# A change to a kernel

A Trainium2 kernel in Tile. Each change is traced through the code before it is run; then its result is given, and at the end why.

## The inputs

From the reference program:

~~~python
D_MODEL = 1024
BATCH = 1
SEQ = 1024
DEPTH = 1
MEM_LEN = 256
CHUNK = 128
SG_GROUPS = 8
SG_GROUP_DIM = 64
SG_WIDTH = SG_GROUPS * SG_GROUP_DIM
MLA_HEADS = 8
MLA_NOPE = 64
MLA_ROPE = 32
MLA_V = 64
MLA_QK = MLA_NOPE + MLA_ROPE
MLA_Q_RANK = 384
MLA_KV_RANK = 256
MLA_WIDTH = MLA_HEADS * MLA_V
MEM_HEADS = 4
MEM_HEAD_DIM = 128
MEM_WIDTH = MEM_HEADS * MEM_HEAD_DIM
N_BRANCH = 3
D_FF = 2816
ROPE_BASE = 10000.0
EPS = 1e-6
Q_BLOCK = 128
NEG = -1e30
COL_U = 0
COL_V = COL_U + SG_WIDTH
COL_CQ = COL_V + SG_WIDTH
COL_CKV = COL_CQ + MLA_Q_RANK
COL_KR = COL_CKV + MLA_KV_RANK
COL_QM = COL_KR + MLA_ROPE
COL_GATE = COL_QM + MEM_WIDTH
IN_COLS = COL_GATE + N_BRANCH * D_MODEL
kernel_name = "hybrid_gated_sgu_mla_memxattn_macaron"
_drawn_inputs = setup_inputs
def setup_inputs(seed: int = 0) -> dict:
    key = jax.random.key(seed)
    ks = iter(jax.random.split(key, 40))
    def nrm(shape, scale):
        return jax.random.normal(next(ks), shape, jnp.float32) * scale
    def gain(n):
        return 1.0 + nrm((DEPTH, n), 0.05)
    L = DEPTH
    d = D_MODEL
    x = nrm((BATCH, SEQ, d), 1.0)
    mem = nrm((BATCH, MEM_LEN, d), 1.0)
    offset = jax.random.randint(next(ks), (BATCH, 1), 0, 1024, dtype=jnp.int32)
    positions = offset + jnp.arange(SEQ, dtype=jnp.int32)[None, :]
    return {
        "x": x,
        "mem": mem,
        "positions": positions,
        "ffn1_norm": gain(d),
        "ffn1_w_gu": nrm((L, d, 2 * D_FF), d ** -0.5),
        "ffn1_w_down": nrm((L, D_FF, d), D_FF ** -0.5),
        "mix_norm": gain(d),
        "w_in": nrm((L, d, IN_COLS), d ** -0.5),
        "b_gate": nrm((L, N_BRANCH * d), 0.02),
        "sg_ln_g": gain(SG_WIDTH),
        "sg_ln_b": nrm((L, SG_WIDTH), 0.02),
        "sg_w": nrm((L, SG_GROUPS, CHUNK, CHUNK), 0.5 * CHUNK ** -0.5),
        "sg_b": 1.0 + nrm((L, SG_GROUPS, CHUNK), 0.1),
        "mla_cq_norm": gain(MLA_Q_RANK),
        "mla_w_uq": nrm((L, MLA_Q_RANK, MLA_HEADS * MLA_QK), MLA_Q_RANK ** -0.5),
        "mla_ckv_norm": gain(MLA_KV_RANK),
        "mla_w_ukv": nrm((L, MLA_KV_RANK, MLA_HEADS * (MLA_NOPE + MLA_V)), MLA_KV_RANK ** -0.5),
        "mla_q_norm": gain(MLA_QK),
        "mla_k_norm": gain(MLA_QK),
        "mem_norm": gain(d),
        "mem_w_kv": nrm((L, d, 2 * MEM_WIDTH), d ** -0.5),
        "mem_q_norm": gain(MEM_HEAD_DIM),
        "mem_k_norm": gain(MEM_HEAD_DIM),
        "w_branch_a": nrm((L, SG_WIDTH, d), SG_WIDTH ** -0.5),
        "w_branch_b": nrm((L, MLA_WIDTH, d), MLA_WIDTH ** -0.5),
        "w_branch_c": nrm((L, MEM_WIDTH, d), MEM_WIDTH ** -0.5),
        "w_out": nrm((L, d, d), d ** -0.5),
        "ffn2_norm": gain(d),
        "ffn2_w_gu": nrm((L, d, 2 * D_FF), d ** -0.5),
        "ffn2_w_down": nrm((L, D_FF, d), D_FF ** -0.5),
    }
def setup_inputs(seed=0):
    import zlib
    import numpy as np
    out = dict(_drawn_inputs(seed))
    spreads = {}
    factors = {'ffn1_norm': 2.752,
     'b_gate': 8.0,
     'sg_ln_g': 53.845,
     'sg_ln_b': 200.0,
     'mla_cq_norm': 8.0,
     'mla_ckv_norm': 8.0,
     'mla_q_norm': 8.0,
     'mla_k_norm': 8.0,
     'mem_norm': 8.0,
     'mem_q_norm': 8.0,
     'mem_k_norm': 8.0,
     'ffn2_norm': 3.354,
     'sg_b': 8.0}
    for name, (base, spread) in spreads.items():
        noise = np.random.default_rng([zlib.crc32(name.encode()), seed]).standard_normal(out[name].shape)
        drawn = base * np.exp(spread * noise) if base else spread * noise
        out[name] = __import__('jax').numpy.asarray(drawn.astype(out[name].dtype))
    for name, factor in factors.items():
        out[name] = (out[name] * factor).astype(out[name].dtype)
    return out
~~~

## The kernel

This version passes the check below. Parts that the changes do not touch are left out, as marked.

~~~python
from contextlib import ExitStack
from itertools import chain
import concourse.bass as bass
import concourse.tile as tile
from concourse import mybir
from concourse._compat import with_exitstack
from concourse.masks import make_identity
F32 = mybir.dt.float32
F32R = mybir.dt.float32r
BF16 = mybir.dt.bfloat16
I32 = mybir.dt.int32
ACT = mybir.ActivationFunctionType
ALU = mybir.AluOpType
AXX = mybir.AxisListType.X
P = 128
D = 1024
S = 1024
DT = D // P
NT = S // P
# ... lines 20 to 23 left out
H = 8
NOPE = 64
ROPE = 32
QK = NOPE + ROPE
VD = 64
QR = 384
KVR = 256
MH = 4
# ... lines 32 to 37 left out
QM = U + SGW // P
CQ = QM + MH
CKV = CQ + QR // P
KR = CKV + KVR // P
UNITS = (KR + 1) // 2
MEM_AT = 8
TIE = 0
class Kernel:
    def __init__(self, ctx, tc, a, out):
        self.tc, self.nc, self.a, self.out, self.last = tc, tc.nc, a, out, None
# ... lines 48 to 50 left out
        self.hp = pool("hp", 16)
# ... lines 52 to 54 left out
        self.ps = pool("ps", 1, space=bass.MemoryType.PSUM)
        self.dram = pool("dram", 1, space=bass.MemoryType.DRAM)
    def h4(self, dt=F32):
        return self.hp.tile([P, 2, 512], dt, name="h4", tag="h", bufs=16)
# ... lines 59 to 61 left out
    def x4(self, dt=F32):
        return self.xp.tile([P, 2, 512], dt, name="x4", tag="x", bufs=10)
    def split_pair(self, room=None):
        return tuple((room or self.x4)(F32R).rearrange("p a w -> p (a w)") for _ in range(2))
    def raw(self, dt=F32):
        return self.wp.tile([P, D], dt, name="raw", tag="raw", bufs=3)
    def wide(self, tag, dt=F32R):
        return self.wp.tile([P, D], dt, name=tag, tag=tag, bufs=5)
    def row(self):
        return self.tp.tile([P, 512], F32, name="t", tag="t", bufs=6)
    def fetch(self, src, rooms=()):
        n, width = src.shape[1:]
        per, rooms = D // width, list(rooms)
        for k0 in range(0, n, per):
            m = min(per, n - k0)
            raw = rooms.pop(0)().rearrange("p a w -> p (a w)") if rooms else self.raw()
            raw = raw[:, :m * width]
            self.nc.sync.dma_start(raw, src[:, k0:k0 + m, :].rearrange("p k w -> p (k w)"))
            yield m, width, raw
    def load(self, src, tiles=None, **kw):
        return self.convert(self.fetch(src), tiles, **kw)
    def convert(self, fetched, tiles=None, pool=(), copy=None):
        out, at = [], 0
        for m, width, raw in fetched:
            hi, lo = tiles() if tiles else (self.wide("whi"), self.wide("wlo"))
# ... lines 87 to 94 left out
    def single(self):
        return self.pm.tile([P, 512], F32, name="one", tag="one", bufs=4)
    def banks(self, name):
        return self.tc.tile_pool(name=name, bufs=1, space=bass.MemoryType.PSUM)
    def bank(self):
        return self.ps.tile([P, 512], F32, name="bank", tag="b", bufs=4)
    def split(self, hi, lo, src, eng=None, copy=None):
        (copy or self.nc.scalar.copy)(hi, src)
        return (eng or self.nc.vector).tensor_tensor(lo, src, hi.bitcast(F32), op=ALU.subtract)
    def split_gain(self, hi, lo, src, g, late=False):
        i = self.nc.scalar.activation(hi, src, ACT.Copy, scale=g)
        if late:
            self.after(i, self.last)
        self.nc.vector.scalar_tensor_tensor(
            lo, in0=src, scalar=g, in1=hi.bitcast(F32), op0=ALU.mult, op1=ALU.subtract
        )
# ... lines 111 to 114 left out
        self.last = mmul(out, s[1], m[0], start=False, stop=last, **kw)
# ... lines 116 to 124 left out
        for _ in range(3):
# ... lines 126 to 145 left out
    def rms(self, ss, n, width):
        return self.drain(self.rms_steps(ss, n, width))
# ... lines 148 to 157 left out
        self.ones = const.tile([P, 1], F32, name="ones")
# ... lines 159 to 200 left out
        half = ROPE // 2
# ... lines 202 to 209 left out
        room = [self.row().rearrange("p (k t f) -> p k t f", k=4, t=NT) for _ in range(2)]
# ... lines 211 to 270 left out
        half = ROPE // 2
        c1, s2, c2, s1 = tabs
# ... lines 273 to 278 left out
        eng.tensor_tensor(r[0], x1, c1, op=ALU.mult)
        eng.tensor_tensor(r[1], x2, s2, op=ALU.mult)
        eng.tensor_tensor(r[2], x2, c2, op=ALU.mult)
        eng.tensor_tensor(r[3], x1, s1, op=ALU.mult)
        eng.tensor_tensor(o1, r[0], r[1], op=ALU.subtract)
        eng.tensor_tensor(o2, r[2], r[3], op=ALU.add)
    def norm_feed(self, acc, x, w, eng=None, late=False):
# ... lines 286 to 291 left out
        (eng or self.nc.vector).tensor_tensor(acc, acc, sq, op=ALU.add)
        return acc
    def token_sums(self, acc, late=False, bank=None):
# ... lines 295 to 302 left out
    def norm_scale(self, r, late=False, bank=None):
        n = r.shape[-1]
        b = (bank or self.bank)()
        for t in range(n):
            i = self.nc.tensor.transpose(
                b[:, t * P:(t + 1) * P], r[:, t:t + 1].to_broadcast([P, P]), self.ident)
            if late and t == 0:
                self.after(i, self.last)
        return b[:, :n * P]
# ... lines 312 to 320 left out
    def norm_put(self, hi, lo, x, g, scale, eng=None):
        self.split(hi, lo, self.norm_rows(x, g, scale), eng)
    def to_feature(self, dst, srcs, gain=None):
# ... lines 324 to 334 left out
        raw = self.raw()
# ... lines 336 to 353 left out
        acc = [None] * 2
# ... lines 355 to 358 left out
        acc = [None] * 2
# ... lines 360 to 363 left out
    def qkv(self, cq, ckv, krs, krr, eps, rc, aside):
        nc, a, tc = self.nc, self.a, self.tc
        half = ROPE // 2
        wq = self.load(a["mla_w_uq"])
        wk = [self.load(a["mla_w_ukv"][g]) for g in range(2)]
        T = 2
# ... lines 370 to 454 left out
    def branches(self, br, yt, sink, halves, rooms=(), first=3):
        nc, a, w, rooms = self.nc, self.a, {}, list(rooms)
# ... lines 457 to 485 left out
        st = self.small.tile([P, 2, 6], F32, name="bn", tag="bn")
# ... lines 487 to 516 left out
        yt, st = [], {}
# ... lines 518 to 565 left out
        nc.vector.tensor_tensor(x, x, r.unsqueeze(2).to_broadcast([P, nh, MD]), op=ALU.mult)
# ... lines 567 to 569 left out
            x = [p.tile([P, D], F32, name=f"{n}_{y}") for y in ("hi", "lo")]
# ... lines 571 to 616 left out
            def turn(i):
                pt = [tuple(self.wide(n).rearrange("p (h q) -> p h q", h=MH) for n in ("whi", "wlo")) for _ in range(2)]
                for k, pr in enumerate(st[i]):
                    for m in range(2):
                        self.to_feature4(
                            tuple(t[:, :, k * P:(k + 1) * P] for t in pt[m]),
                            [pr[:, hh, m * P:(m + 1) * P] for hh in range(MH)])
                st[i] = pt
# ... lines 625 to 661 left out
    def attention(self, vv, before):
        nc, tc = self.nc, self.tc
        scale = QK ** -0.5
        yt, st, qkt, ysum, inv = [], {}, {}, {}, {}
        with tc.tile_pool(name="att", bufs=1) as p:
# ... lines 667 to 719 left out
            def turn(h, j):
                prs, out = st[h, j], []
                for c in range(j + 1):
                    if c % 2 == 0:
                        hi, lo = (self.wide(n).rearrange("p (c q) -> p c q", c=2) for n in ("whi", "wlo"))
                    b = self.bank()
                    order = (2 * c + 1, 2 * c)
                    for s, kk in enumerate(order):
                        for t in range(2):
                            if kk <= 2 * j + t:
                                at = (2 * s + t) * P
                                nc.tensor.transpose(b[:, at:at + P], prs[t][:, kk * P:(kk + 1) * P], self.ident)
                    dst = hi[:, c % 2], lo[:, c % 2]
# ... lines 733 to 739 left out
            def value(h, j):
# ... lines 741 to 747 left out
                rows, other = slice(own, own + VD), slice(VD - own, 2 * VD - own)
# ... lines 749 to 792 left out
        self.pair = {}
# ... lines 794 to 835 left out
    def branch_b(self, yb, mc, w4):
# ... lines 837 to 839 left out
        rooms = iter([self.x4, self.x4, self.raw, self.raw, self.raw, self.h4, self.h4, self.x4])
        rooms2 = iter([w4, w4, w4, self.x4])
        t2, diff = {}, {}
        def put(room, src, j, *names):
            hi, lo = room(F32R), room(F32R)
            self.split(hi, lo, src)
            for i, n in enumerate(names):
                op[n][j] = hi[:, i], lo[:, i]
        def step(j):
            raw = self.wide("wlo", F32)
# ... lines 850 to 852 left out
            hi, lo = self.wide("whi"), self.wide("wlo")
# ... lines 854 to 872 left out
            def first():
                if j % 2 == 0:
                    t2[j // 2] = [next(rooms2)(F32R) for _ in range(2)]
                diff[j], v = self.row(), nc.vector
                v.tensor_tensor(s[1][:, 0], s[1][:, 0], s[0][:, 0], op=ALU.subtract)
                v.tensor_tensor(diff[j], s[1][:, 1], s[1][:, 0], op=ALU.subtract)
                op["t2"][j] = tuple(x[:, j % 2] for x in t2[j // 2])
                self.split(*op["t2"][j], diff[j])
            def second():
                t = diff.pop(j).unsqueeze(1).to_broadcast([P, 2, 512])
                nc.vector.tensor_tensor(s[0], s[0], t, op=ALU.subtract)
                put(self.h4, s[0], j, "t3", "t4")
# ... lines 885 to 892 left out
    def project(self, operands, norm, sink, ffn, load):
# ... lines 894 to 899 left out
        def weights(n, q):
            split = n not in ("s1", "s4")
            raw = [(stage.pop(0) if stage else self.raw)()] if split else [self.wide(x, F32) for x in ("whi", "wlo")]
# ... lines 903 to 911 left out
            if split:
                hi, lo = self.wide("whi"), self.wide("wlo")
                self.split(hi, lo, raw[0])
            else:
                hi, lo = (x.bitcast(F32R) for x in raw)
            two = [x.rearrange("p (c w) -> p c w", c=2) for x in (hi, lo)]
            ws[n, 2 * q], ws[n, 2 * q + 1] = ([x[:, i] for x in two] for i in range(2))
        def product(out, n, u, t, first=False, mid=None):
            while todo and (u % 2 == 0 and todo[0] in ahead[n, u // 2] or (n, u) not in ws):
                weights(*todo.pop(0))
            w = ws.pop((n, u))
            for j in range(4):
                self.mm3(
                    out, tuple(x[:, j * P:(j + 1) * P] for x in w), op[t][j],
                    first and j == 0, j == 3, skip_group_check=True)
                if j == 1 and mid:
                    mid()
        v = nc.vector
        t = norm.t.t
        def add(half, c, b, last=False):
            x = norm.x(half, c)
            v.tensor_tensor(x, x, b, op=ALU.add)
            if last:
                norm.feed(half, c)
                sink(half, c)
        def scale(c):
# ... lines 938 to 943 left out
        def cast(name, p, x):
            hi, lo = (self.h4(F32R) for _ in range(2))
# ... lines 946 to 988 left out
        def close():
# ... lines 990 to 1018 left out
            lo = cast("b22", 0, t[0, 2])
# ... lines 1020 to 1023 left out
            lo = cast("b22", 1, t[0, 3])
# ... lines 1025 to 1028 left out
            lo = cast("t3", 0, t[0, 0])
            times(1)
            lo2 = cast("t3", 1, t[0, 1])
# ... lines 1032 to 1034 left out
            lo()
# ... lines 1036 to 1047 left out
        return close
    def store(self, rows, half, c):
        cols = slice(half * 512, half * 512 + 512)
        n = 1 if half == 1 and c >= DT - 2 else 2
        if n == 1 or c % 2:
            self.nc.sync.dma_start(
                self.out[c - n + 1:c + 1, :, cols].rearrange("c p t -> p c t"),
                rows.t[half, c // 2][:, c % 2 - n + 1:c % 2 + 1])
    def store_end(self, rows, c, e):
        cols = slice(512 + e.start, 512 + e.stop)
        self.nc.sync.dma_start(self.out[c, :, cols], rows(1, c)[:, e])
    def run(self):
        nc, tc, a = self.nc, self.tc, self.a
        x1d, x2d = (self.dram.tile([2, DT // 2, P, 2, 512], F32, name=n) for n in ("x1d", "x2d"))
        def from_input(rows, half, p):
            cols = slice(half * 512, half * 512 + 512)
            nc.sync.dma_start(
                rows.take(half, p), a["x"][2 * p:2 * p + 2, :, cols].rearrange("c p t -> p c t"))
        def keep(dst, rows, half, c):
            if c % 2:
                nc.sync.dma_start(dst[half, c // 2], rows.t[half, c // 2])
        with tc.tile_pool(name="f1", bufs=1) as fp, self.banks("f1ps") as self.pm:
            self.constants()
# ... lines 1071 to 1077 stand in the diff
            next(late)
            rows = Rows(self)
            norm = OpNorm(self, rows, lambda: self.g_mix)
            gates = Gates(self, a["w_in"], fp, norm)
            r0 = self.const.tile([P, 4], F32, name="r0")
            first = norm.first()
            first[1] = lambda: (nc.vector.tensor_copy(r0, norm.r[0]), norm.turn(0))
            def sink(half, c):
                norm.feed(half, c)
                keep(x1d, rows, half, c)
            ffn.down(
                rows, lambda half, p: from_input(rows, half, p), sink,
                gates.schedule(first), late)
            gates.run(x1d, r0)
            self.z = self.sig = gates.z
            self.zparts = gates.parts
        with self.banks("mixps") as self.pm:
            y = self.mixer(norm)
        with tc.tile_pool(name="f2", bufs=1) as fp, self.banks("f2ps") as self.pm:
            rows = Rows(self)
            norm = OpNorm(self, rows, lambda: self.g_ffn2)
            ffn = SwiGLU(self, a["ffn2_w_gu"], a["ffn2_w_down"], fp, norm, 2)
            op = self.branch_b(*y, ffn.w4)
            close = self.project(
                op, norm, lambda half, c: keep(x2d, norm.t, half, c), ffn,
                lambda half, p: nc.sync.dma_start(rows.take(half, p), x1d[half, p]))
            E = mybir.EngineType
            with tc.manual_schedule(engines={E.PE, E.DVE, E.Activation}):
                w = close()
                t1 = [ffn.w4] * 3 + [self.x4]
                ffn.units(
                    (0, 1), w, extra=2, kinds=(self.single, self.single, self.bank, self.bank, self.bank),
                    late=1, turn=3, rooms=lambda dt: t1.pop(0)(dt),
                    opening=[(0, "b22"), (1, "b22"), (0, "t3"), (1, "t3"), (2, "b22"), (2, "t3")])
            ffn.spill(0, self.x4)
            ffn.up(3)
            rows = Rows(self)
            ffn.down(
                rows, lambda half, p: nc.sync.dma_start(rows.take(half, p), x2d[half, p]),
                lambda half, c: self.store(rows, half, c), final=[slice(0, 256), slice(256, 512)])
# ... lines 1118 to 1125 left out
class OpNorm:
    def __init__(self, k, rows, gain, scaled=False):
        self.k, self.x, self.t, self.gain, self.scaled = k, rows, rows, gain, scaled
        self.acc, self.r, self.s, self.op = {}, {}, {}, {}
    def feed(self, half, c, eng=None):
        self.acc[half] = self.k.norm_feed(self.acc.get(half), self.x(half, c), 512, eng)
    def sums(self, half):
        k = self.k
        self.r[half] = k.rms(k.token_sums(self.acc.pop(half), late=k.last is not None), 4, D)
    def turn(self, half):
        k = self.k
        self.s[half] = k.norm_scale(self.r[half], late=k.last is not None)
    def norm(self, half, p):
        t, s, v = self.t.t[half, p], self.s[half], self.k.nc.vector
        if self.scaled:
            v.tensor_tensor(t, t, s.unsqueeze(1).to_broadcast([P, 2, 512]), op=ALU.mult)
            return t
        for k in range(2):
            c = 2 * p + k
            v.scalar_tensor_tensor(
                t[:, k], in0=t[:, k], scalar=self.gain()[:, c:c + 1], in1=s, op0=ALU.mult, op1=ALU.mult)
        return t
    def put(self, name, p, src, room=None):
        k = self.k
        hi, lo = ((room or k.h4)(F32R) for _ in range(2))
        k.split(hi, lo, src)
        self.op.setdefault(name, {})[p] = (hi, lo)
    def first(self):
        return [lambda: self.sums(0), lambda: self.turn(0), lambda: self.part(0), lambda: self.part(1)]
    def part(self, p):
        for piece in self.pieces(p):
            piece()
    def pieces(self, p):
        t, v = self.t.t, self.k.nc.vector
        def rows():
            self.norm(0, 2 + p)
            self.norm(0, p)
        def low():
            v.tensor_tensor(t[0, p], t[0, 2 + p], t[0, p], op=ALU.subtract)
            self.put("t3", p, t[0, p])
        return rows, lambda: self.put("b22", p, t[0, 2 + p]), low
    def t2(self, p):
        t = self.t.t[1, p]
        self.k.nc.vector.tensor_tensor(t, self.t.t[0, p], t, op=ALU.add)
        return t
    def t1(self, p):
        t = self.t.t[0, 2 + p]
        self.k.nc.vector.tensor_tensor(t, t, self.t.t[1, p], op=ALU.subtract)
        return t
    def t4(self, p):
        t = self.t.t[1, 2 + p]
        self.k.nc.vector.tensor_tensor(t, t, self.t.t[1, p], op=ALU.subtract)
        return t
# ... lines 1179 to 1185 stand in the diff
        return self.k.raw(dt).rearrange("p (a w) -> p a w", a=2)
    def fetch(self, f, rooms=None):
        t = [room() for room in rooms or [self.k.x4] * 4]
        for p in range(2):
            self.nc.sync.dma_start(t[p], self.w[f][:, 2 * p:2 * p + 2])
        self.quad[f] = t
    def sums(self, f):
        (a1, a2, sa, sb), v = self.quad[f], self.nc.vector
        a11, a12, a22, a21 = a1[:, 0], a1[:, 1], a2[:, 0], a2[:, 1]
        s2, s1, s3, s4 = sa[:, 0], sa[:, 1], sb[:, 0], sb[:, 1]
        if f in self.summed:
            return
        self.summed.add(f)
        i = v.tensor_tensor(s3, a11, a21, op=ALU.subtract)
        if self.mark is not None:
            self.k.after(i, self.mark)
        v.tensor_tensor(s2, a22, s3, op=ALU.subtract)
        v.tensor_tensor(s4, a12, s2, op=ALU.subtract)
# ... lines 1204 to 1214 stand in the diff
    def product(self, out, w, name, op, first=True, mid=None):
        for j in range(4):
            m = tuple(x[:, j % 2] for x in self.norm.op[op][j // 2])
            s = tuple(x[:, j * P:(j + 1) * P] for x in w[name])
            self.k.mm3(out, s, m, first and j == 0, j == 3, skip_group_check=True)
            if j == 1 and mid:
# ... lines 1221 to 1226 stand in the diff
        pass
    def unit(self, f, after=False, begun=None, w=None):
        k, nc = self.k, self.nc
        if begun is None:
            self.sums(f)
            w = w or {}
            for p in "astl":
                if not (p == "a" and "a11" in w or p == "s" and "s2" in w):
                    w |= self.weights(f, p)
            del self.quad[f]
            a, x, y = (k.single(), k.single(), k.bank()) if after else (k.bank(), k.single(), k.single())
        else:
            x0, y, w, kind = begun
            a, x = kind(), kind()
            w |= self.weights(f, "l")
# ... lines 1242 to 1248 stand in the diff
        self.mark = self.add(v1, p1, x)
        self.product(a, w, "a12", "b21", False)
        self.emit(f, 0, 1, None, a)
        self.product(x, w, "s1", "t1", False)
        v2 = k.row()
        self.add(v2, p1, x)
        if begun is None:
            self.flush()
            self.product(y, w, "s3", "t3")
# ... lines 1258 to 1264 stand in the diff
            self.product(y, w, "a22", "t4", False)
            self.emit(f, 0, 0, v2, x0)
        self.emit(f, 1, 1, v1, y)
    def units(self, fs, w=(), extra=None, kinds=None, late=0, turn=1, rooms=None, then=None, opening=None):
        k, nc, norm = self.k, self.nc, self.norm
        w = dict(w)
        kf, kg, kh, ka, kz = kinds or (k.single, k.bank, None, k.single, k.bank)
        kinds = dict(zip((*fs, extra), (kf, kg, kh)))
        x, y, a, z, p1, v1 = ({} for _ in range(6))
        f, g = fs
        us = (*fs, extra) if extra is not None else fs
        for u in us:
            if u not in w:
                self.sums(u)
                w[u] = self.weights(u, "t")
        def weigh(u, part):
            w[u] |= self.weights(u, part)
        n = 0
        for u in us:
            x[u], y[u] = (kinds[u]() for _ in range(2))
        for i, name in opening or [(i, name) for i in range(len(us)) for name in ("t3", "b22")]:
            u = us[i]
            out, s = (y[u], "s3") if name == "t3" else (x[u], "s4")
            self.product(out, w[u], s, name, mid=(lambda: norm.turn(1)) if opening and n == turn else None)
            if n == late and 1 not in norm.r:
                norm.sums(1)
                weigh(f, "a")
                weigh(g, "a")
            if n == turn and not opening:
                norm.turn(1)
            n += 1
        def put(name, src, rooms=None):
            for p in range(2):
                norm.put(name, p, src[p], rooms)
        b11 = [norm.norm(1, p) for p in range(2)]
        norm.put("b11", 0, b11[0])
        if "a11" not in w[f]:
            weigh(f, "a")
        norm.put("b11", 1, b11[1])
        if "a11" not in w[g]:
            weigh(g, "a")
        b21 = [norm.norm(1, 2 + p) for p in range(2)]
# ... lines 1307 to 1310 left out
        def keep(u):
            p1[u] = k.row()
            nc.scalar.copy(p1[u], a[u])
        t2 = [norm.t2(p) for p in range(2)]
# ... lines 1315 to 1317 left out
        t1 = [norm.t1(0)]
# ... lines 1319 to 1331 left out
        t4 = []
# ... lines 1333 to 1340 left out
        for p, u in enumerate(fs):
            v2 = p1[u]
# ... lines 1343 to 1365 left out
class Gates(Seven):
    def __init__(self, k, w, pool, norm):
        super().__init__(k, w, pool, norm)
        self.z = [k.dram.tile([P, 2, 512], F32, name=f"gate{i}") for i in range(2 * UNITS)]
        split = [*range(QM, CQ)]
        self.parts = {n: tuple(k.dram.tile([P, 2, 512], F32, name=f"{x}{n}") for x in ("zhi", "zlo")) for n in split}
        self.o, self.sums_todo, self.later, self.bank = {}, [], [], None
    def schedule(self, first):
        x4, h4, raw = self.k.x4, self.k.h4, self.raw
        sums, turn = first[:2]
# ... lines 1376 to 1381 left out
    def memory(self, rooms):
# ... lines 1383 to 1386 left out
        acc = None
# ... lines 1388 to 1391 left out
        for d in range(DT):
            if d % 2 == 0:
                x = raws[d // 4][:, d % 4:d % 4 + 2]
                acc = k.norm_feed(acc, x.rearrange("p d m -> p (d m)"), 512)
# ... lines 1396 to 1406 left out
    def memory_out(self, ks, vs, acc):
# ... lines 1408 to 1419 left out
        def turn():
            t = [k.wide(y) for y in ("whi", "wlo")]
            for h in range(0, MH, 2):
                k.to_feature(
                    tuple(y[:, h * ML:(h + 2) * ML] for y in t),
                    [x[:, c, h + i] for i in range(2) for c in range(2)], k.mk_g)
            for i in range(2):
                nc.sync.dma_start(k.mkv["mk"][i], t[i].bitcast(F32))
        self.later += [lambda: None] * 3 + [turn]
    def out_sums(self, u, rooms):
        k, nc = self.k, self.nc
        a1, a2, sa, sb = (t() for t in rooms)
        nc.sync.dma_start(a1.rearrange("p a w -> p (a w)"), k.a["w_out"][u].rearrange("p k w -> p (k w)"))
        nc.sync.dma_start(a2.rearrange("p a w -> p (a w)"), k.a["w_out"][u + 4].rearrange("p k w -> p (k w)"))
        a11, a12, a21, a22 = a1[:, 0], a1[:, 1], a2[:, 0], a2[:, 1]
        s2, s3, s1, s4 = sa[:, 0], sa[:, 1], sb[:, 0], sb[:, 1]
        g = nc.gpsimd.tensor_tensor
        g(s3, a21, a11, op=ALU.subtract)
        g(s2, a22, s3, op=ALU.add)
        g(s4, a12, s2, op=ALU.subtract)
        g(s1, a21, a22, op=ALU.add)
# ... lines 1441 to 1445 left out
    def square_sums(self, n, half, d):
# ... lines 1447 to 1452 left out
        def go():
            for t in range(4 * half, 4 * half + 4):
                at = t * MH + n - QM
# ... lines 1456 to 1465 left out
    def begin(self, f, i, half, row, ps, into=None):
# ... lines 1467 to 1473 left out
        if row is not None:
            self.add(d, row, ps)
            ps = d
# ... lines 1477 to 1497 left out
    def run(self, x1d, r0):
        k, norm, x4, w4 = self.k, self.norm, self.k.x4, self.w4
        last = UNITS - 1
# ... lines 1501 to 1506 left out
        E = mybir.EngineType
        with k.tc.manual_schedule(engines={E.PE, E.DVE, E.Activation}):
            self.units((0, 1), extra=2, kinds=(k.bank, k.single, k.single, k.bank, k.bank), late=1, turn=2)
        with k.tc.manual_schedule(engines={E.PE}):
            for f in range(3, last + 1):
                self.fetch(f, [x4, w4, x4, w4] if (last - f) % 2 else [x4] * 4)
                if f == last:
                    more = k.fetch(k.a["w_v"], [x4, x4])
                    k.w_v = chain([next(more) for _ in range(2)], more)
                    for p in range(2):
                        norm.t.t[0, p] = w4()
                        self.nc.sync.dma_start(norm.t.t[0, p], x1d[0, p])
                    norm.s[0] = k.norm_scale(r0)
# ... lines 1520 to 1522 left out
                turn = [x4, w4, x4, w4], [x4] * 4
                if MEM_AT > f >= MEM_AT - 4:
                    self.out_sums(f - MEM_AT + 4, turn[(last - f + 1) % 2])
                if f == MEM_AT:
                    self.memory(turn[(last - f) % 2] + turn[(last - f + 1) % 2])
                if 2 * f >= CQ and self.bank is not None:
                    self.flush()
                    nc = self.nc
                    nc.vector.tensor_copy(k.zsums, self.bank[:, :NT * MH])
                    self.bank = None
            for p in range(2):
                norm.put("b12", p, norm.t.t[0, p])
class SwiGLU(Seven):
    KT = FT // 2
    def __init__(self, k, w_gu, w_down, pool, norm, n):
        super().__init__(k, w_gu, pool, norm)
        self.w_down, self.hid, self.sg = w_down, {}, {}
        self.td = {
            i: k.dram.tile([P, self.KT, 512], F32, name=f"td{i}_{n}")
            for i in ("b11", "b21", "b22", "t1", "t2", "t3", "t4")}
    def hidden(self, f):
        if f not in self.hid:
            self.hid[f] = self.raw()
        return self.hid[f]
    def gate(self, f, col, sg):
        h = self.hid[f][:, col]
        self.nc.vector.tensor_tensor(h, h, sg, op=ALU.mult)
# ... lines 1550 to 1557 stand in the diff
            def end():
                silu(c, c)
                self.gate(f, 1, c)
            return end
        else:
            self.add(self.hidden(f)[:, 1 - half], row, ps)
            if half == 1:
                return lambda: self.gate(f, 0, self.sg.pop(f))
# ... lines 1566 to 1668 stand in the diff
        ta, tb = (room or self.raw)(), self.w4()
        b11, b12, b21, b22 = h1[:, 1], h1[:, 0], h2[:, 1], h2[:, 0]
        eng = nc.vector if j < 2 else nc.gpsimd
        sub = lambda d, x, y: eng.tensor_tensor(d, x, y, op=ALU.subtract)
        t1, t2, t3, t4 = ta[:, 0], ta[:, 1], tb[:, 0], tb[:, 1]
        sub(t1, b12, b11)
        sub(t2, b22, t1)
        sub(t3, b22, b12)
        sub(t4, b21, t2)
        for n, t in (("b11", b11), ("b21", b21), ("b22", b22), ("t3", t3), ("t1", t1), ("t2", t2), ("t4", t4)):
            nc.sync.dma_start(self.td[n][:, j], t)
    def up(self, first, w=None):
        with self.k.tc.manual_schedule(engines={mybir.EngineType.PE}):
            for f in range(first, FT):
                if f not in self.quad:
# ... lines 1684 to 1690 stand in the diff
        k, nc, KT, x = self.k, self.nc, self.KT, rows
        E = mybir.EngineType
        v = nc.vector
        steps = [range(j, min(j + 2, KT)) for j in range(0, KT, 2)]
        last = len(steps) - 1
        loops = [("a11", "b11"), ("a12", "b21"), ("s2", "t2"), ("s3", "t3"), ("a22", "t4"), ("s1", "t1"), ("s4", "b22")]
        order = [(n, s) for n in range(len(loops)) for s in range(len(steps))]
        quad = [{} for _ in steps]
        ready, split = {}, {}
        def weight(s, name):
            js = steps[s]
            t = (self.w4 if name == "a12" or name == "a21" and s > 3 else k.h4)()[:, :len(js)]
            half, cols = (int(name[2]) - 1), slice(512 * (int(name[1]) - 1), 512 * int(name[1]))
            src = self.w_down[2 * js[0] + half:2 * js[-1] + half + 1:2, :, cols]
            nc.sync.dma_start(t, src.rearrange("j p w -> p j w"))
            quad[s][name] = t
        def operand(n, s):
            js = steps[s]
            t = self.w4()[:, :len(js)]
            nc.sync.dma_start(t, self.td[loops[n][1]][:, js[0]:js[-1] + 1])
            ready[n, s] = t
        parts = [(1, 2), (1, 3), (0, 2), (0, 3), (0, 0), (0, 1), (1, 0), (1, 1)]
        def fetch(n, s):
            if n == 0:
                weight(s, "a11")
            operand(n, s)
            if n == 1:
                weight(s, "a12")
            if n == 0 and s:
                weight(s - 1, "a21")
            if n == 1 and s == 0:
                weight(last, "a21")
            if n == 2:
                weight(s, "a22")
            if parts and (n, s) >= (0, 3):
                load(*parts.pop(0))
        def sums(name, s):
            q = quad[s]
            d, a, b, op = {
                "s3": ("a11", "a11", "a21", ALU.subtract), "s2": (None, "a22", "s3", ALU.subtract),
                "s4": ("a12", "a12", "s2", ALU.subtract), "s1": ("a21", "a21", "a22", ALU.add)}[name]
            t = q[d] if d else self.raw()[:, :len(steps[s])]
            v.tensor_tensor(t, q[a], q[b], op=op)
            q[name] = t
# ... lines 1735 to 1753 left out
        banks, held, copies = None, [], []
        todo = list(order)
        work = {}
        def at(n, s, *fs):
# ... lines 1758 to 1768 left out
        def keep():
            b = banks
            copies.extend(self.raw() for _ in range(2))
            for c in range(4):
                nc.scalar.activation(copies[c // 2][:, c % 2], b[c], ACT.Copy, scale=0.5)
# ... lines 1774 to 1786 left out
        with k.tc.manual_schedule(engines={E.PE, E.SP, E.DVE, E.Activation}):
# ... lines 1788 to 1839 left out
def layout(inputs):
# ... lines 1841 to 1859 left out
    u, v, cq, ckv, kr, qm, gate = np.split(w, ends, 1)
# ... lines 1861 to 1897 left out
~~~

## The check

Each version is built for the chip and then run in the instruction-level simulator with its race detector on. The run must end, and the outputs must be finite and agree with the reference within bounds. A version can fail by a data race, a semaphore race, a deadlock, NaN or inf, wrong values, a read of memory that it has not written, or a refusal by the build. The simulator fills memory that was never written with NaN and refuses most reads of bytes that still belong to an earlier tile. Tile gives a tile its slot at its first write; tiles of one tag take their slots in the order in which the code first writes them, while other ready work may be reordered; a deadlock over slots is found when the kernel is built.

## Change 1, to the kernel above

~~~diff
--- before.py
+++ after.py
@@ -1071,7 +1071,7 @@
             g_ffn1 = self.const.tile([P, DT], F32, name="g_ffn1")
             norm = OpNorm(self, Rows(self), lambda: g_ffn1, True)
             ffn = SwiGLU(self, a["ffn1_w_gu"], a["ffn1_w_down"], fp, norm, 1)
-            ffn.up(3, ffn.start(
+            ffn.up(4, ffn.start(
                 lambda half, p: from_input(norm.t, half, p),
                 lambda: nc.sync.dma_start(g_ffn1, a["ffn1_norm"])))
             late = self.late_constants()
@@ -1179,7 +1179,7 @@
 class Seven:
     def __init__(self, k, w, pool, norm):
         self.k, self.nc, self.norm, self.w, self.pool = k, k.nc, norm, w, pool
-        self.quad, self.mark, self.summed = {}, None, set()
+        self.quad, self.mark, self.summed, self.after = {}, None, set(), None
     def w4(self, dt=F32):
         return self.pool.tile([P, 2, 512], dt, name="w4", tag="w4", bufs=11)
     def raw(self, dt=F32):
@@ -1204,11 +1204,9 @@
         v.tensor_tensor(s1, a21, a22, op=ALU.add)
     def weights(self, f, part):
         k = self.k
-        a1, a2, sa, sb = self.quad[f]
-        src, names = {
-            "a": (a1, ("a11", "a12")), "s": (sa, ("s2", "s1")), "t": (sb, ("s3", "s4")),
-            "l": (a2[:, :1], ("a22",))}[part]
+        at, names = {"a": (0, ("a11", "a12")), "s": (2, ("s2", "s1")), "t": (3, ("s3", "s4")), "l": (1, ("a22",))}[part]
         n = len(names)
+        src = self.quad[f][at][:, :n]
         hi, lo = (k.wide(x).rearrange("p (a w) -> p a w", a=2)[:, :n] for x in ("whi", "wlo"))
         k.split(hi, lo, src)
         return {x: (hi[:, i], lo[:, i]) for i, x in enumerate(names)}
@@ -1221,6 +1219,8 @@
                 mid()
     def add(self, out, x, y):
         return self.nc.vector.tensor_tensor(out, x, y, op=ALU.add)
+    def scaled(self, out, x):
+        return self.nc.vector.tensor_tensor(out, x, self.after, op=ALU.mult)
     def emit(self, *args):
         self.begin(*args)()
     def flush(self):
@@ -1242,7 +1242,10 @@
             del self.quad[f]
         self.product(a, w, "a11", "b11")
         p1 = k.row()
-        nc.scalar.copy(p1, a)
+        if self.after is None:
+            nc.scalar.copy(p1, a)
+        else:
+            self.scaled(p1, a)
         self.flush()
         self.product(x, w, "s2", "t2")
         v1 = k.row()
@@ -1258,7 +1261,7 @@
             self.emit(f, 1, 0, v2, y)
             self.product(x, w, "s4", "b22", False)
             self.flush()
-            self.emit(f, 0, 0, p1, x)
+            self.emit(f, 0, 0, p1, x, p1)
             self.product(y, w, "a22", "t4", False)
         else:
             self.emit(f, 1, 0, v2, y)
@@ -1550,8 +1553,12 @@
     def begin(self, f, i, half, row, ps, into=None):
         silu = lambda out, x: self.nc.scalar.activation(out, x, ACT.Silu)
         if row is None:
-            self.sg[f] = self.k.row()
-            silu(self.sg[f], ps)
+            self.sg[f] = t = self.k.row()
+            if self.after is None:
+                silu(t, ps)
+            else:
+                self.scaled(t, ps)
+                silu(t, t)
         elif i == 0:
             c = self.k.row() if into is None else into
             self.add(c, row, ps)
@@ -1566,103 +1573,248 @@
         return lambda: None
     def start(self, load_x, load_g):
         k, nc, norm, E = self.k, self.nc, self.norm, mybir.EngineType
-        v = nc.vector
-        bank = {0: [k.bank() for _ in range(2)], 1: [k.single() for _ in range(2)]}
-        scale = {}
-        def feed(half, c):
-            norm.feed(half, c)
-            x, g = norm.x(half, c), norm.gain()[:, c:c + 1]
-            if half == 0 and c < 4:
-                v.tensor_scalar(x, x, g, None, op0=ALU.mult)
+        v, g = nc.vector, nc.gpsimd
+        t, us = norm.t.t, range(4)
+        gain = lambda c: norm.gain()[:, c:c + 1]
+        wide = lambda n: k.wide(n).rearrange("p (a w) -> p a w", a=2)
+        w, a, x, y, z, p1, v1 = ({} for _ in range(7))
+        st, acc = [], {}
+        def quad(u, i, room, cut=1):
+            q = self.quad.setdefault(u, [None] * 4)
+            q[i] = room()
+            for e in range(cut):
+                s = slice(2 * e // cut, 2 * (e + 1) // cut)
+                nc.sync.dma_start(q[i][:, s], self.w[u][:, 2 * i:2 * i + 2][:, s])
+        def spare(u, *rooms):
+            self.quad[u][2:] = [r() for r in rooms]
+        def rows(p):
+            hi, lo = (k.h4(F32R) for _ in range(2))
+            norm.op.setdefault(("b11", "b21")[p // 2], {})[p % 2] = hi, lo
+            for e in range(2):
+                k.split_gain(hi[:, e], lo[:, e], t[1, p][:, e], gain(2 * p + e))
+        def weigh(u, part):
+            w.setdefault(u, {}).update(self.weights(u, part))
+        def weigh_first():
+            hi, lo = wide("whi"), wide("wlo")
+            w[0] = {n: (hi[:, i], lo[:, i]) for i, n in enumerate(("a11", "a12"))}
+            for n, src in (("a11", self.quad[0][0][:, 0]), ("a12", self.quad[0][0][:, 1])):
+                yield k.split(*w[0][n], src)
+        def square(half, c, n, eng, add):
+            src = norm.x(half, c)
+            first = half not in acc
+            if first:
+                acc[half] = dst = st[0][:, half]
             else:
-                nc.scalar.activation(x, x, ACT.Copy, scale=g)
-        def rows(half, cs):
-            a1, a2 = self.quad[0]
-            for c in cs:
-                for b, t in zip(bank[half], ((a1, c // 4), (a2, 1 - c // 4))):
-                    w = t[0][:, t[1], c % 4 * P:c % 4 * P + P]
-                    k.last = nc.tensor.matmul(b, w, norm.x(half, c), start=c == 0, stop=c == DT - 1)
-        def keep(half):
-            if not half:
-                scale[2] = self.w4()
-            scale[half] = scale[2][:, half]
-            nc.scalar.copy(scale[half], norm.s[half])
-        def leave(half):
-            if 0 not in self.hid:
-                self.hidden(0)
-            if not half:
-                gate[2] = self.w4()
-            gate[half] = gate[2][:, half]
-            for d, x in zip((gate[half], self.hid[0][:, 1 - half]), bank[half]):
-                nc.scalar.copy(d, x)
-        def finish():
-            for half in range(2):
-                v.tensor_tensor(gate[half], gate[half], scale[half], op=ALU.mult)
-                nc.scalar.activation(gate[half], gate[half], ACT.Silu)
-            for half in range(2):
-                h = self.hid[0][:, 1 - half]
-                v.tensor_tensor(h, h, scale[half], op=ALU.mult)
-            for half in range(2):
-                self.gate(0, 1 - half, gate[half])
-        gate, d = {}, []
-        t = norm.t.t
-        with k.tc.manual_schedule(engines={E.PE, E.DVE, E.Activation, E.SP}):
-            load_x(0, 0)
+                dst = st[1 + n // 2][:, n % 2]
+            if eng is nc.scalar:
+                eng.activation(dst, src, ACT.Square)
+            else:
+                eng.tensor_tensor(dst, src, src, op=ALU.mult)
+            if not first:
+                add.tensor_tensor(acc[half], acc[half], dst, op=ALU.add)
+        def sums(u, *names):
+            (a1, a2, sa, sb), ops = self.quad[u], {}
+            a11, a12, a22, a21 = a1[:, 0], a1[:, 1], a2[:, 0], a2[:, 1]
+            s2, s1, s3, s4 = sa[:, 0], sa[:, 1], sb[:, 0], sb[:, 1]
+            self.summed.add(u)
+            for n in names:
+                o, c, d, op = {
+                    "s3": (s3, a11, a21, ALU.subtract), "s2": (s2, a22, s3, ALU.subtract),
+                    "s4": (s4, a12, s2, ALU.subtract), "s1": (s1, a21, a22, ALU.add)}[n]
+                g.tensor_tensor(o, c, d, op=op)
+        def first(u):
+            a[u] = k.single()
+            self.product(a[u], w[u], "a11", "b11")
+        def copy(u):
+            p1[u] = k.row()
+            nc.scalar.copy(p1[u], a[u])
+        def second(u):
+            self.product(a[u], w[u], "a12", "b21", False)
+        def gate(u):
+            self.sg[u] = self.hidden(u)[:, 0] if u < 3 else k.row()
+            self.scaled(self.sg[u], a[u])
+            nc.scalar.activation(self.sg[u], self.sg[u], ACT.Silu)
+        def both(s):
+            return s.unsqueeze(1).to_broadcast([P, 2, 512])
+        with k.tc.manual_schedule(engines={E.PE, E.DVE, E.Activation, E.SP, E.Pool}):
+            load_x(1, 0)
             load_g()
-            self.fetch(0, [self.w4] * 2)
-            for p in range(1, 4):
-                load_x(0, p)
-            self.fetch(1, [self.w4] * 4)
-            for p in range(4):
-                load_x(1, p)
-            self.fetch(2, [self.w4] * 4)
+            quad(0, 0, self.w4, 2)
+            load_x(1, 1)
+            quad(1, 0, self.w4)
+            load_x(1, 2)
+            quad(2, 0, self.w4)
+            for h, p in ((1, 3), (0, 2), (0, 3), (0, 0), (0, 1)):
+                load_x(h, p)
+            quad(3, 0, k.x4)
+            for u in range(3):
+                quad(u, 1, self.w4)
+            for u in range(3):
+                spare(u, self.w4, self.w4 if u < 2 else k.x4)
+            st += [self.raw() for _ in range(3)]
+            split = weigh_first()
+            rows(0)
+            next(split)
+            rows(1)
+            next(split)
+            weigh(1, "a")
+            rows(2)
+            rows(3)
+            weigh(2, "a")
+            first(0)
+            first(1)
+            first(2)
+            square(1, 0, 0, nc.scalar, g)
+            square(1, 1, 0, nc.scalar, g)
+            copy(0)
+            square(1, 2, 1, nc.scalar, g)
+            square(1, 3, 0, nc.scalar, g)
+            copy(1)
+            for c in range(4, DT):
+                square(1, c, c % 2, nc.scalar, g)
+                square(0, c, 2 + c % 2, v, v)
+            second(0)
+            second(1)
+            for c in range(4, DT):
+                v.tensor_scalar(norm.x(0, c), norm.x(0, c), gain(c), None, op0=ALU.mult)
+            copy(2)
+            weigh(3, "a")
+            first(3)
             for c in range(4):
-                feed(0, c)
-            rows(0, range(4))
-            for c in range(4, DT):
-                feed(0, c)
-                if c % 2:
-                    p = c // 2 - 2
-                    d.append(k.x4())
-                    v.tensor_tensor(d[p], t[0, 2 + p], t[0, p], op=ALU.subtract)
-            norm.sums(0)
-            self.sums(1)
-            rows(0, (4, 5))
-            norm.turn(0)
-            rows(0, (6, 7))
-            t[0, 0], t[0, 1] = d
-            w = {}
+                square(0, c, 2 + c % 2, nc.scalar, v)
+            copy(3)
+            b = k.bank()
+            for h in (1, 0):
+                for i in range(4):
+                    nc.tensor.matmul(
+                        b[:, 4 * h + i:4 * h + i + 1], acc[h][:, i * P:(i + 1) * P], k.ones, start=True, stop=True)
+            for u in range(3):
+                sums(u, "s3", "s2", "s4")
+            r = k.rms(b[:, :8], 8, D)
+            second(2)
+            second(3)
             for c in range(4):
-                feed(1, c)
-            t3, b22 = norm.norm(0, 0), norm.norm(0, 2)
-            rows(1, range(4))
-            w[1] = self.weights(1, "t")
-            for c in (4, 5):
-                feed(1, c)
-            norm.put("t3", 0, t3)
-            norm.put("b22", 0, b22)
-            t3, b22 = norm.norm(0, 1), norm.norm(0, 3)
-            for c in (6, 7):
-                feed(1, c)
-            rows(1, (4, 5))
-            norm.sums(1)
-            norm.put("t3", 1, t3)
-            norm.put("b22", 1, b22)
-            rows(1, (6, 7))
-            norm.turn(1)
-            keep(0)
-            keep(1)
-            leave(0)
-            leave(1)
-            self.sums(2)
-            w[2] = self.weights(2, "t")
-            self.fetch(3)
-            t1 = [self.w4] * 3 + [k.x4]
-            w = self.units((1, 2), w, turn=None, rooms=lambda dt: t1.pop(0)(dt), then=3)
-            finish()
-        self.hid[3] = k.x4()
-        self.fetch(4, [k.x4, self.w4, k.x4, k.x4])
-        return w
+                v.scalar_tensor_tensor(
+                    norm.x(0, c), in0=norm.x(0, c), scalar=gain(c), in1=norm.x(0, 4 + c),
+                    op0=ALU.mult, op1=ALU.subtract)
+            weigh(0, "t")
+            norm.s[0] = k.norm_scale(r[:, :4])
+            norm.s[1] = scale = k.row()
+            nc.scalar.copy(scale, k.norm_scale(r[:, 4:]))
+            self.after = scale
+            for u in range(3):
+                sums(u, "s1")
+            for p in range(2):
+                v.tensor_tensor(t[0, 2 + p], t[0, 2 + p], both(norm.s[0]), op=ALU.mult)
+                norm.put("b22", p, t[0, 2 + p])
+            x[0] = k.bank()
+            self.product(x[0], w[0], "s4", "b22")
+            gate(0)
+            gate(1)
+            weigh(1, "t")
+            x[1] = k.single()
+            self.product(x[1], w[1], "s4", "b22")
+            for p in range(2):
+                v.scalar_tensor_tensor(
+                    t[0, p], in0=t[0, p], scalar=-1.0, in1=both(norm.s[0]), op0=ALU.mult, op1=ALU.mult)
+                norm.put("t3", p, t[0, p])
+                if not p:
+                    weigh(2, "t")
+            quad(3, 1, k.x4)
+            gate(2)
+            gate(3)
+            x[2] = k.single()
+            self.product(x[2], w[2], "s4", "b22")
+            for u in range(4):
+                g.tensor_tensor(p1[u], p1[u], scale, op=ALU.mult)
+            for u in range(3):
+                y[u] = (k.single, k.single, k.bank)[u]()
+                self.product(y[u], w[u], "s3", "t3")
+            def scale_rows(p):
+                for e in range(2):
+                    s = t[1, p][:, e]
+                    v.scalar_tensor_tensor(
+                        s, in0=s, scalar=gain(2 * p + e), in1=scale, op0=ALU.mult, op1=ALU.mult)
+            t2 = []
+            for p in range(2):
+                scale_rows(p)
+                t2.append(norm.t2(p))
+                norm.put("t2", p, t2[p], self.w4)
+                weigh(p, "s")
+            for u in range(2):
+                z[u] = k.bank()
+                self.product(z[u], w[u], "s2", "t2")
+            t1, pair = [self.w4] * 3 + [k.x4], k.x4()
+            for p in range(2):
+                norm.put("t1", p, norm.t1(p), lambda dt: t1.pop(0)(dt))
+            for u in range(2):
+                v1[u] = pair[:, u]
+                self.add(v1[u], p1[u], z[u])
+                self.product(z[u], w[u], "s1", "t1", False)
+            for p in range(2):
+                scale_rows(2 + p)
+                norm.put("t4", p, norm.t4(p), k.x4)
+                weigh(p, "l")
+            spare(3, self.w4, self.w4)
+            sums(3, "s3", "s2", "s4", "s1")
+            def close(u):
+                self.add(v1[u], v1[u], y[u])
+                h = self.hidden(u)[:, 0]
+                v.tensor_tensor(h, v1[u], self.sg.pop(u), op=ALU.mult)
+            def turn(u):
+                c = p1[u]
+                self.add(c, c, x[u])
+                nc.scalar.activation(c, c, ACT.Silu)
+            for u in range(2):
+                self.add(p1[u], p1[u], z[u])
+                self.add(self.hidden(u)[:, 1], p1[u], y[u])
+                self.product(y[u], w[u], "a22", "t4", False)
+                turn(u)
+            weigh(2, "s")
+            weigh(2, "l")
+            z[2] = k.bank()
+            self.product(z[2], w[2], "s2", "t2")
+            for u in range(2):
+                self.gate(u, 1, p1[u])
+                close(u)
+                del self.quad[u]
+            weigh(3, "s")
+            v1[2] = k.row()
+            self.add(v1[2], p1[2], z[2])
+            self.product(z[2], w[2], "s1", "t1", False)
+            z[3] = k.single()
+            self.product(z[3], w[3], "s2", "t2")
+            weigh(3, "t")
+            self.add(p1[2], p1[2], z[2])
+            self.add(self.hidden(2)[:, 1], p1[2], y[2])
+            self.product(y[2], w[2], "a22", "t4", False)
+            turn(2)
+            v1[3] = k.row()
+            self.add(v1[3], p1[3], z[3])
+            self.product(z[3], w[3], "s1", "t1", False)
+            weigh(3, "l")
+            self.gate(2, 1, p1[2])
+            close(2)
+            del self.quad[2]
+            self.hid[3] = k.x4()
+            y[3] = k.single()
+            self.product(y[3], w[3], "s3", "t3")
+            v2 = k.row()
+            self.add(v2, p1[3], z[3])
+            self.fetch(4)
+            self.sums(4)
+            w[4] = self.weights(4, "a")
+            self.product(z[3], w[3], "s4", "b22", False)
+            self.add(self.hidden(3)[:, 1], v2, y[3])
+            self.product(y[3], w[3], "a22", "t4", False)
+            w[4] |= self.weights(4, "s")
+            x[3] = z[3]
+            turn(3)
+            self.gate(3, 1, p1[3])
+            close(3)
+            del self.quad[3]
+        self.spill(0, k.x4)
+        return w[4]
     def spill(self, j, room=None):
         nc = self.nc
         h1, h2 = self.hid.pop(2 * j), self.hid.pop(2 * j + 1)
@@ -1684,7 +1836,7 @@
                     self.fetch(f)
                 self.unit(f, f == first, w=w if f == first else None)
                 if f == first and w:
-                    self.spill(0, self.k.x4)
+                    self.spill(1)
                 if f % 2 and f < FT - 1:
                     self.spill(f // 2)
     def down(self, rows, load, sink, tasks=(), aside=iter(()), ahead=3, final=None):
~~~

### Trace

1. The diff, hunk by hunk.
 - `run`: `ffn.up(3, ...)` becomes `ffn.up(4, ...)`; `start` now returns weights of unit 4.
 - `Seven.__init__`: new attribute `self.after = None`.
 - `weights`: indexes `self.quad[f][at]` rather than unpacking four; tags `whi`, `wlo`.
 - `scaled`: VectorE multiply by `self.after`.
 - `unit`: `p1` is copied or scaled; `emit(f, 0, 0, p1, x, p1)` passes `into`.
 - `begin`: gate row scaled before Silu.
 - `start`: rewritten, with four units in flight; tags `w4` (11), `x` (10), `h` (16), `raw`, `t` (6), `one` (4), `b` (4).
 - `up`: `spill(1)` after the first unit; `spill(0, k.x4)` moves to the end of `start`.

2. PSUM banks. `single` has 4 slots and `bank` 4 slots, together eight banks of 2 KiB.
 Singles in order: a0, a1, a2, a3, x1, x2, y0, y1, z3, y3. x1 takes a0's slot, so a0's last reader `gate(0)` must precede the first x1 matmul. In code `gate(0)`, `gate(1)` come before `x[1]`. x2 takes a1, also after `gate(1)`. y0 takes a2 and y1 takes a3, both after `gate(2)`, `gate(3)`. z3 takes x1's slot and y3 takes x2's, if slots rotate.
 Last readers: x1 in `turn(1)`, before z3's product. x2 in `turn(2)`, before y3's product. Both singles close.

3. Banks: b (sums), norm_scale(0), norm_scale(1), x0, y2, z0, z1, z2. y2 takes b's slot; b's reader is `k.rms`, earlier. z0 and z1 take the two norm_scale banks: `norm.s[0]` is read by the b22 and t3 scaling of p=0 and 1, both earlier, and the other is read once by the copy into `scale`. z2 takes z0's, last read by `self.add(p1[u], p1[u], z[u])` for u = 0, written earlier. After that `unit(4, after=True)` takes singles and a bank, whose holders y0, y1, z3 are read before `start` ends. No cycle in banks.

4. Rows, tag `t`, six slots: p1[0], p1[1], p1[2], p1[3], `scale`, sg[3] fill six if `rms` uses none of that tag (its lines are left out).
 `gate(3)`: `u < 3` is false, so `k.row()`; the others go to `hidden(u)[:, 0]`. Next `v1[2] = k.row()`: a seventh row. Its predecessor must be released: p1[0], last read in `self.gate(0, 1, p1[0])`, issued before. `v1[3]` takes p1[1]'s, last read by `self.gate(1, 1, p1[1])`, before. `v2` takes the next freed: p1[2], last read by `self.gate(2, 1, p1[2])`, before v2. So rows close.
 `scale` is kept in `self.after` and read in later units: `self.scaled(p1, a)`. Does a later row take its slot? Tile releases after all accessors, and in slots from a free pool the long-lived `scale` holds one of six; five are left for `unit`: p1, v1, v2, sg and c. With `into=p1` the c row is dropped for one emission, which fits that purpose.

5. Is `self.after` ever wrong for another user? `Gates` and the second SwiGLU are new objects with `after` None. Within ffn1 the operands: `b11`, `b21` are `split_gain` of raw x times gain, unscaled by the row norm. So a11·b11 + a12·b21 needs a factor `scale`. `gate` scales a; `g.tensor_tensor(p1[u], p1[u], scale)` scales p1. In `unit` 4 p1 = scaled(a) and the later `emit(f, 0, 1, None, a)` goes to the branch with `row is None`, scaled there. The other operands t2, t1, t4, t3, b22 are scaled. Consistent.

6. GpSimd operands: `p1[u]` and `scale` are SBUF rows, not PSUM; legal. `sums` on GpSimd are SBUF. `square(..., nc.scalar, g)` adds SBUF tiles. The skill's PSUM page bars GpSimd from PSUM; no such operand appears.
 `v.scalar_tensor_tensor(... in1=both(norm.s[0]))` has one PSUM input, `t[0,p]` in SBUF. `norm_put`'s subtract reads SBUF. `self.add(p1, p1, z)`: one PSUM input. `self.add(v1[u], v1[u], y[u])`: one. Legal.

7. Algebra of signs. `t[0, c]` becomes x·g − x(4+c), the latter already gain-multiplied: b12−b22; times −1·s gives b22−b12 = t3, as in the old `t[0, 2+p] - t[0, p]`. `t2` = t[0,p] + t[1,p] = t3 + b11; old meaning the same. `t1` = t[0,2+p] − t[1,p], where `t[1, p]` is it still b11? `norm.t2` writes `t = self.t.t[1, p]` in place, so t[1,p] is t2 by then; b22 − t2 = b12 − b11 = t1, as the `spill` lines have `t1 = b12 - b11`. `t4` = b21 − t2. `scale_rows(2+p)` scales t[1,2+p] by gain(4+2p+e), matching chunk index. Correct. `square` of raw t[1,p] precedes `scale_rows` in code.
 For half 0, `square(0, c)` with c ≥ 4 precedes `tensor_scalar` gain on the same x; c < 4 precedes the `scalar_tensor_tensor`. Fine.

8. Accumulator st: `first` for half 1 writes st[0][:,1], for half 0 st[0][:,0]. Scratch: half 1 uses n 0 and 1, thus st[1]; half 0 uses n 2 and 3, thus st[2]. `st` has three raws, `bufs=3` on the k tag or the pool's own `Seven.raw` (`self.k.raw(dt)`). The first `hidden(0)` is a fourth raw, taken at `gate(0)`. Its predecessor st[0], st[1], st[2] are read before the `rms`. hidden(0..2) take three raws; hid[3] is x4. Closes.
 In the stats, `rms(b[:, :8], 8, D)`: columns 4h+i; half 0 in 0..3, half 1 in 4..7; `r[:, 4:]` feeds `scale`. Half 1 is b11/b21's tokens, consistent.

9. w4 slots, 11: quad a1 of 0, 1, 2 (3), a2 of 0, 1, 2 (6), spares 0: two (8), 1: two (10), 2: one (11). Then t2 puts: `norm.put("t2", p, t2[p], self.w4)` needs four w4, in order hi, lo for p=0 and hi, lo for p=1. Slots already free by then: a1 of units 0, 1, 2 (last read by GpSimd `s3` and `s4`) and sb of 0 and 1 (after `weigh(p, "t")`), five in all; one remains after t2. t1 wants three: that one, plus sa of 0 and 1, freed by `weigh(p, "s")` in the t2 loop. Held then: a2 ×3, sa of 2, t2 ×4, t1 ×3 = 11, exactly full. `spare(3, self.w4, self.w4)` takes a2 of 0 and 1, released by `weigh(p, "l")` just above. No wait points at later code.

10. x slots, 10, taking `Rows.take` to use this tag (its lines are left out; the old code fits that). Eight rows, quad 3's a1, sb of 2: ten. quad 3's a2 reuses sb of 2 after `weigh(2, "t")`. The last t1 half and `pair` take t[0,0] and t[0,1], dead after `norm.t2`. t4 for p=0 takes t[0,2], t[0,3]; for p=1 takes t[1,0], t[1,2], dead after `norm.t4(0)`. Then t[1,1] and t[1,3] free two, and three come from quad 3's a1 (after `sums(3)`), its a2 (after `weigh(3, "l")`) and `pair` (after `close(1)`): five, for the four of `fetch(4)` and `hid[3]`. Ten again. `spill(0, k.x4)` takes unit 4's a1, last read by `sums(4)` and `weights(4, "a")`, both earlier. Tight, but every predecessor precedes.

11. h: b11 and b21 eight, b22 four, t3 four: 16 of 16. whi/wlo, five each: order 0a 1a 2a 3a 0t 1t 2t 0s 1s 0l 1l 2s 2l 3s 3t 3l 4a 4s. The sixth, 1t, replaces 0a after `second(0)`; 0l replaces 0t after y0's product; 2l replaces 0s after z0's `s1`; 4s replaces 2l after y2's `a22`. All earlier in code.

12. Do the merged sums lose a term? For u < 3, x holds only s4·b22, yet `self.add(p1[u], p1[u], z[u])` has added s2·t2 + s1·t1 before `turn`. For u = 3, `x[3] = z[3]` carries all three and p1[3] is untouched, with `v2` separate. Both agree with `unit`. v1 takes z before `s1` accumulates, and y before `a22`; Tile orders that overwrite.

13. Handover: `w[4]` holds a11, a12, s2, s1, so `unit(4)` loads only t and l. hid 0 and 1 go in `spill(0)`, 2 and 3 in `spill(1)`, then f = 5 gives `spill(2)`: no gap. For the second FFN `w` is None, f = 3 spills 1 as before. `weigh_first` builds its tiles at the first `next(split)`, before any use. In `Gates`, `into=p1` lands in lines left out; p1 has no reader after that emission in the printed part of `unit`.

14. Statistics matmuls: eight single-column groups in one bank, each start and stop. The Trainium skill's PSUM page says `first_mm` clears bits, not data, so finished columns survive.

15. No fault was found. The riskiest access is the reuse of x and w4 slots at exactly 10 and 11; the releases by `norm.t2`, `norm.t4(0)` and `weigh(p, "s")` close it. Residual doubt rests on hidden `rms_steps`, `Rows` and the Gates lines. The forecast is a pass.

Verdict before the run: it passes the check (chance of passing: 82 in 100).

### Result

The version passed the check. It also gave the right result on a Trainium2 chip.

## Why change 1 passed

A near version deadlocked:

~~~text
DeadlockException: Deadlock detected!
Tile h4_3338 (needed by I-3339, InstDMACopy from kernel.py::1857) is waiting for a slot of tag 'h' of pool 'hp' (bufs=16); all of that tag's slots are held by h4_146, h4_147, h4_156, h4_157, h4_168, h4_169, h4_174, h4_175, h4_388, h4_389, h4_393, h4_394, h4_434, h4_435, h4_443, h4_444.
Tile w4_568 (needed by I-570, InstTensorTensor from kernel.py::103) is waiting for a slot of tag 'w4' (without tag= or offset=, a tile's tag is its name) of pool 'f1' (bufs=11); all of that tag's slots are held by w4_131, w4_133, w4_135, w4_141, w4_514, w4_515, w4_525, w4_526, w4_559, w4_560, w4_567.
[cut]
~~~

From that version to this one:

~~~diff
--- before.py
+++ after.py
@@ -1745,6 +1745,4 @@
                 z[u] = k.bank()
                 self.product(z[u], w[u], "s2", "t2")
-            spare(3, self.w4, self.w4)
-            sums(3, "s3", "s2", "s4", "s1")
             t1, pair = [self.w4] * 3 + [k.x4], k.x4()
             for p in range(2):
@@ -1758,4 +1756,6 @@
                 norm.put("t4", p, norm.t4(p), k.x4)
                 weigh(p, "l")
+            spare(3, self.w4, self.w4)
+            sums(3, "s3", "s2", "s4", "s1")
             def close(u):
                 self.add(v1[u], v1[u], y[u])
~~~

The tightest place is tag `w4` of pool `f1`, 11 slots. When the `t1` operands are put, three `a2` tiles, `sa` of unit 2 and four `t2` tiles hold eight. The other three slots, two of them freed by `weigh(p, "s")`, are exactly what `t1 = [self.w4] * 3 + [k.x4]` needs.

The near version wrote `spare(3, self.w4, self.w4)` and `sums(3, ...)` first. Its two tiles, likely w4_559 and w4_560, left one slot. The first `t1` tile, likely w4_567, took that, and w4_568, written by the tensor_tensor of `split`, waits. The list of 11 holders fits: three `a2`, one `sa`, four `t2`, two spares, one `t1`. The next to go free are `a2` of units 0 and 1, last read by `weigh(p, "l")`, which the code places after the waiting puts in a manual schedule covering DVE and Activation. That closes the cycle. The wait on tag `h` is likely downstream.

In the passing version the pair comes after `weigh(p, "l")`, so the spares take those two slots. The deciding rule, first writes of one tag in code order, is given in the check; the message confirms the holders. The near version yields no program, so nothing of it reaches a chip; this version also ran correctly on one.

The trace in hindsight. Step 9 decided it: its 11 of 11 and the release by `weigh(p, "l")` are exactly what the near version breaks.

Step 3 is false in "a bank, whose holders y0, y1, z3": those three are singles; the bank's earlier holders are bank tiles such as `y[2]` and `z[0]`, also read before `start` ends. Step 10 is false in "t[1,2], dead after norm.t4(0)": `norm.t4(0)` writes that tile, and the following `norm.put` reads it, so it dies after the put. Step 12 is false in "and y before `a22`": `close(u)` adds `y[u]` to `v1[u]` after the `a22` product, as `unit` does; it is the add into `self.hidden(u)[:, 1]` that reads `y[u]` before it. None of the three changes the result.

Steps 4, 10, 13 and 15 lean on left-out lines (`rms_steps`, `Rows`, Gates). The pass settles those doubts for this build and this chip run.

To carry over. When a manual schedule fills a tag to its last slot, list the holders at each first write in code order, and check that no slot needed is freed only by work that the schedule holds behind that write, above all for tiles written early for later use.
